# A change to a kernel

A Trainium2 kernel in raw Bass. Each change is traced through the code before it is run; then its result is given, and at the end why.

## The inputs

From the reference program:

~~~python
D_MODEL = 1024
BATCH = 1
SEQ = 512
DEPTH = 1
CHUNK = 64
DN_HEADS = 8
DN_HEAD_DIM = 128
DN_WIDTH = DN_HEADS * DN_HEAD_DIM
CONV_WIDTH = 4
AT_HEADS = 8
AT_HEAD_DIM = 64
AT_WIDTH = AT_HEADS * AT_HEAD_DIM
LEFT_CHUNKS = 8
BAND = LEFT_CHUNKS + 1
REL_CLIP = 256
N_EXPERTS = 64
TOP_K = 6
EXPERT_DIM = 256
SHARED_DIM = 256
ROUTED_SCALE = 2.5
MOE_BLOCK = 128
ALPHA = (2 * DEPTH) ** 0.25
BETA_INIT = (8 * DEPTH) ** -0.25
LN_EPS = 1e-5
RMS_EPS = 1e-6
L2_EPS = 1e-6
NEG_INF = -1e30
_IN_SPLITS = (DN_WIDTH, DN_WIDTH, DN_WIDTH, DN_WIDTH, DN_HEADS, DN_HEADS,
              AT_WIDTH, AT_WIDTH, AT_WIDTH, D_MODEL, D_MODEL)
IN_COLS = sum(_IN_SPLITS)
SPLIT_POINTS = tuple(int(v) for v in np.cumsum(_IN_SPLITS)[:-1])
kernel_name = "hybrid_deltanet_chunkattn_moe_deepnorm"
_drawn_inputs = setup_inputs
def setup_inputs(seed: int = 0) -> dict:
    key = jax.random.key(seed)
    ks = jax.random.split(key, 24)
    L, D = DEPTH, D_MODEL
    nrm = jax.random.normal
    dt = jnp.exp(jax.random.uniform(ks[4], (L, DN_HEADS)) * (math.log(0.1) - math.log(0.001))
                 + math.log(0.001))
    return {
        'x': nrm(ks[0], (BATCH, SEQ, D), jnp.float32),
        'w_in': nrm(ks[1], (L, D, IN_COLS), jnp.float32) * D ** -0.5,
        'conv_w': nrm(ks[2], (L, CONV_WIDTH, 3 * DN_WIDTH), jnp.float32) * CONV_WIDTH ** -0.5,
        'a_log': jnp.log(jax.random.uniform(ks[3], (L, DN_HEADS), jnp.float32, 1.0, 16.0)),
        'dt_bias': dt + jnp.log(-jnp.expm1(-dt)),
        'dn_norm_w': 1.0 + 0.02 * nrm(ks[5], (L, DN_HEAD_DIM), jnp.float32),
        'rel_table': 0.5 * nrm(ks[6], (L, AT_HEADS, 2 * REL_CLIP + 1), jnp.float32),
        'w_branch_a': nrm(ks[7], (L, DN_WIDTH, D), jnp.float32) * DN_WIDTH ** -0.5,
        'w_branch_b': nrm(ks[8], (L, AT_WIDTH, D), jnp.float32) * AT_WIDTH ** -0.5,
        'w_out': nrm(ks[9], (L, D, D), jnp.float32) * D ** -0.5 * BETA_INIT,
        'ln1_g': 1.0 + 0.02 * nrm(ks[10], (L, D), jnp.float32),
        'ln1_b': 0.02 * nrm(ks[11], (L, D), jnp.float32),
        'router_w': nrm(ks[12], (L, D, N_EXPERTS), jnp.float32) * D ** -0.5,
        'router_bias': 0.01 * nrm(ks[13], (L, N_EXPERTS), jnp.float32),
        'expert_w_gate_up': nrm(ks[14], (L, N_EXPERTS, D, 2 * EXPERT_DIM), jnp.float32) * D ** -0.5,
        'expert_w_down': nrm(ks[15], (L, N_EXPERTS, EXPERT_DIM, D), jnp.float32)
                         * EXPERT_DIM ** -0.5 * BETA_INIT,
        'shared_w_gate_up': nrm(ks[16], (L, D, 2 * SHARED_DIM), jnp.float32) * D ** -0.5,
        'shared_w_down': nrm(ks[17], (L, SHARED_DIM, D), jnp.float32) * SHARED_DIM ** -0.5 * BETA_INIT,
        'ln2_g': 1.0 + 0.02 * nrm(ks[18], (L, D), jnp.float32),
        'ln2_b': 0.02 * nrm(ks[19], (L, D), jnp.float32),
    }
def setup_inputs(seed=0):
    import zlib
    import numpy as np
    out = dict(_drawn_inputs(seed))
    spreads = {}
    factors = {'dn_norm_w': 2.776, 'ln2_g': 2.908, 'ln2_b': 2.842}
    for name, (base, spread) in spreads.items():
        noise = np.random.default_rng([zlib.crc32(name.encode()), seed]).standard_normal(out[name].shape)
        drawn = base * np.exp(spread * noise) if base else spread * noise
        out[name] = __import__('jax').numpy.asarray(drawn.astype(out[name].dtype))
    for name, factor in factors.items():
        out[name] = (out[name] * factor).astype(out[name].dtype)
    return out
~~~

## The kernel

This version passes the check below. Parts that the changes do not touch are left out, as marked.

~~~python
import itertools
from contextlib import ExitStack
import concourse.bass as bass
from concourse import mybir
F32 = mybir.dt.float32
F32R = mybir.dt.float32r
BF16 = mybir.dt.bfloat16
I32 = mybir.dt.int32
ALU = mybir.AluOpType
ACT = mybir.ActivationFunctionType
AX = mybir.AxisListType
P = 128
D = 1024
SEQ = 512
KC = D // P
TT = SEQ // P
HEADS = 8
CONV = 4
LEVELS = 7
# ... lines 20 to 25 left out
NE = 64
TOPK = 6
ED = 256
BLK = 64
NBLK = SEQ // BLK
MAXOVER = SEQ * TOPK // BLK
GROUP = 4
# ... lines 33 to 54 left out
class Memory:
    def __init__(self, nc, ctx):
        self.nc, self.ctx, self.allocated = nc, ctx, []
    def sb(self, name, shape, dt=F32):
        return self.ctx.enter_context(self.nc.sbuf_tensor(name, shape, dt))
    def sem(self, name):
        self.allocated.append(self.nc.alloc_semaphore(name))
        return self.allocated[-1]
# ... lines 63 to 66 left out
        mem = Memory(nc, ctx)
# ... lines 68 to 70 left out
def setup_phase(nc, mem, T, ps, x, w_in, conv_w, a_log, dt_bias, dn_norm_w):
# ... lines 72 to 88 left out
    ident, upper, ones = T["ident"], T["upper"], T["ones"]
    xs, xT, GT = T["x"], T["xT"], T["GT"]
# ... lines 91 to 96 left out
    with nc.Block() as block:
        @block.sync
        def _(sp):
            for t in range(TT):
                sp.dma_start(xs[:, t, :], x[0, t * P:(t + 1) * P, :]).then_inc(x_in[t], 16)
# ... lines 102 to 105 left out
        def _(pool):
            steps = 0
            nc.gpsimd.memset(ones[:, :], 1.0).then_inc(pool_step, 1)
            nc.gpsimd.memset(ident[:, :], 0.0).then_inc(pool_step, 1)
# ... lines 110 to 114 left out
            nc.gpsimd.affine_select(out=ident[:, :], in_=ident[:, :], compare_op=ALU.not_equal, fill=1.0,
                                    base=0, pattern=[[-1, P]], channel_multiplier=1).then_inc(const_ready, 1)
            nc.gpsimd.affine_select(out=upper[:, :], in_=ones[:, :], compare_op=ALU.is_ge, fill=0.0,
                                    base=0, pattern=[[1, P]], channel_multiplier=-1).then_inc(const_ready, 1)
            for l in range(LEVELS):
                b = 1 << l
                half = masks[:, l, :].rearrange("p (m r) -> p m r", r=2 * b)[:, :, b:2 * b]
                pool.wait_ge(pool_step, steps)
                nc.gpsimd.memset(half, 1.0).then_inc(pool_step, 1)
                pool.wait_ge(pool_step, steps + 1)
                nc.gpsimd.affine_select(out=half, in_=half, compare_op=ALU.is_ge, fill=0.0, base=0,
                                        pattern=[[-2 * b, P // (2 * b)], [0, b]],
                                        channel_multiplier=1).then_inc(pool_step, 1)
                pool.wait_ge(pool_step, steps + 2)
                nc.gpsimd.affine_select(out=half, in_=half, compare_op=ALU.is_ge, fill=0.0, base=b - 1,
                                        pattern=[[2 * b, P // (2 * b)], [0, b]],
                                        channel_multiplier=-1).then_inc(pool_step, 1)
                steps += 3
        @block.tensor
        def _(pe):
# ... lines 135 to 160 left out
            nc.tensor.transpose(ps[7][:, 0:96], cw_rows[:, :], ident[0:96, 0:96]).then_inc(cw_psum, 1)
# ... lines 162 to 173 left out
            nc.tensor.transpose(ps[7][0:HEADS * TT, 0:P], gw[:, 0, :], ident[:, :]).then_inc(gc_psum, 1)
# ... lines 175 to 202 left out
        def _(dve):
# ... lines 204 to 216 left out
            nc.vector.tensor_tensor(v(1), a_in, row(0), ALU.add).then_inc(gates_dve, 1)
# ... lines 218 to 221 left out
            nc.vector.tensor_scalar(gw[:, 3, :], gw[:, 3, :], 1.0, None, ALU.add).then_inc(gates_dve, 1)
            dve.wait_ge(gates_act, 4)
            nc.vector.scalar_tensor_tensor(out=gw[:, 2, :], in0=gw[:, 1, :], scalar=0.0, in1=gw[:, 5, :],
                                           op0=ALU.max, op1=ALU.add).then_inc(gates_dve, 1)
# ... lines 226 to 228 left out
            nc.vector.tensor_scalar(gw[:, 0, :], gw[:, 0, :], 1.0, None, ALU.add).then_inc(gates_dve, 1)
# ... lines 230 to 240 left out
            nc.vector.tensor_tensor(gw[:, 1, :], gw[:, 5, :], gw[:, 0, :], ALU.subtract).then_inc(gates_dve, 1)
            dve.wait_ge(gc_psum, 1)
            nc.vector.tensor_copy(T["gcT"][:, :], ps[7][0:HEADS * TT, 0:P]).then_inc(gc_ready, 1)
def delta_phase(nc, mem, T, ps, w_in, rel_table, rel_scratch, gc_rows, sums):
    S = mem.sem
# ... lines 246 to 267 left out
    y_ready = mem.sems("y_ready", LEVELS)
    z_psum = mem.sems("z_psum", LEVELS - 1)
# ... lines 270 to 288 left out
    ident, upper, masks = T["ident"], T["upper"], T["masks"]
# ... lines 290 to 322 left out
    on = mem.sb("on", [P, TT, P])
# ... lines 324 to 340 left out
    with nc.Block() as block:
# ... lines 342 to 387 left out
        def _(pe):
# ... lines 389 to 423 left out
            def body(h, fillers):
# ... lines 425 to 464 left out
                block_products(ps[6], lambda part, n: XT[part, n, :], lambda part, n: ident[part, part]).then_inc(x_psum, 1)
                fill(1)
                for l in range(1, LEVELS - 1):
# ... lines 468 to 475 left out
                    pe.wait_ge(y_ready[l], now)
# ... lines 477 to 480 left out
                    block_products(ps[2], lambda part, n: XT[part, n, :], lambda part, n: Y[part, n, :]).then_inc(z_psum[l], 1)
# ... lines 482 to 491 left out
                pe.wait_ge(y_ready[LEVELS - 1], now)
# ... lines 493 to 535 left out
        def _(pool):
            for part in halves:
                nc.gpsimd.tensor_copy(unit[part, :], ident[part, part]).then_inc(blocks_ready, 1)
# ... lines 539 to 560 left out
        def _(act):
# ... lines 562 to 582 left out
            def body(h, last):
# ... lines 584 to 600 left out
                for l in range(1, LEVELS - 1):
                    act.wait_ge(y_psum[l], now)
                    nc.scalar.copy(Y[:, :, :], packed(ps[7])).then_inc(y_ready[l], 1)
# ... lines 604 to 608 left out
                nc.scalar.copy(Y[halves[1], :, :], packed(ps[7], halves[1])).then_inc(y_ready[LEVELS - 1], 1)
# ... lines 610 to 638 left out
        def _(dve):
            def tap(g, k, head1, first=False):
# ... lines 641 to 648 left out
                else:
                    nc.vector.scalar_tensor_tensor(out=ch[:, g, k:SEQ], in0=bank[:, 0:SEQ - k], scalar=w,
                                                   in1=ch[:, g, k:SEQ], op0=ALU.mult, op1=ALU.add).then_inc(tap_done[g][k], 1)
# ... lines 652 to 673 left out
            def body(h, last):
# ... lines 675 to 683 left out
                nc.vector.tensor_scalar(co[:, 0, :], ssq[:, TT:2 * TT], L2_EPS, None, ALU.add).then_inc(coef[0], 1)
# ... lines 685 to 702 left out
                nc.vector.tensor_tensor(XT[:, :, :], all_packed(unit[:, :]), LO[:, 0, :, :], ALU.subtract).then_inc(xt_ready[0], 1)
# ... lines 704 to 713 left out
                nc.vector.tensor_scalar(qterm[:, :], ssq[:, 0:TT], RMS_EPS * P * P, RMS_EPS * P * P * L2_EPS,
                                        ALU.mult, ALU.add).then_inc(qterm_ready, 1)
                for l in range(1, LEVELS - 1):
                    dve.wait_ge(z_psum[l], now)
                    dve.wait_ge(x_ready[l - 1], now)
                    nc.vector.tensor_tensor(X[:, :, :], X[:, :, :], packed(ps[2]), ALU.subtract).then_inc(x_ready[l], 1)
                    dve.wait_ge(zt_psum[l], now)
                    dve.wait_ge(xt_ready[l - 1], now)
                    if l < LEVELS - 2:
                        nc.vector.tensor_tensor(XT[:, :, :], XT[:, :, :], packed(ps[3]), ALU.subtract).then_inc(xt_ready[l], 1)
                    else:
                        nc.vector.tensor_tensor(XF[halves[0], :, 0:HB], XT[halves[0], :, :], packed(ps[3], halves[0]),
                                                ALU.subtract)
                        nc.vector.tensor_tensor(XF[halves[1], :, HB:P], XT[halves[1], :, :], packed(ps[3], halves[1]),
                                                ALU.subtract).then_inc(xt_ready[l], 1)
# ... lines 729 to 738 left out
                for n in range(TT):
                    if n < TT - 1:
# ... lines 741 to 743 left out
                        else:
                            dve.wait_ge(s_ready[n - 1], now)
                            nc.vector.scalar_tensor_tensor(out=St[:, n % 2, :], in0=St[:, (n - 1) % 2, :],
                                                           scalar=hc[:, 4, n:n + 1], in1=ps[6][:, 0:P],
                                                           op0=ALU.mult, op1=ALU.add).then_inc(s_ready[n], 1)
# ... lines 749 to 753 left out
                nc.vector.tensor_tensor(osq[:, 1, :], osq[:, 0, :], qterm[:, :], ALU.add).then_inc(osum_ready, 1)
# ... lines 755 to 763 left out
def attention_phase(nc, mem, T, ps, w_in, w_a):
    S = mem.sem
# ... lines 766 to 780 left out
    ident, xT, aoT = T["ident"], T["xT"], T["aoT"]
# ... lines 782 to 795 left out
    with nc.Block() as block:
# ... lines 797 to 896 left out
        def _(act):
# ... lines 898 to 909 left out
            def weights(j, kt):
                for e in range(2):
# ... lines 912 to 915 left out
                    nc.scalar.copy(PT[:, kt % 2, e, kt * P:SEQ], ps[4 + e][:, kt * P:SEQ]).then_inc(pt_ready[e], 1)
# ... lines 917 to 940 left out
        def _(dve):
            def biased(j, n):
                L = (n + 1) * P
                count = TT * j + turn_of(n) + 1
                for e in range(2):
# ... lines 946 to 948 left out
                    nc.vector.tensor_tensor(rows_of(j, e, n), ps[2 + e][:, 0:L], bias[:, 2 * j + e, 0:L][:, ::-1],
                                            ALU.add).then_inc(sc_ready[e], 1)
# ... lines 951 to 975 left out
def mix_phase(nc, mem, T, ps, w_in, w_a, w_b, w_out, ln_g, ln_b, x1_rows, router_w, router_bias, ws_gu):
    at = T["at"]
# ... lines 978 to 983 left out
    st_done, ag_done, ln_ln, ln_rs, ln_m, ln_done = T["ln_sems"]
# ... lines 985 to 994 left out
    xs, xT, dnT, aoT, ident, upper, eps = (T[n] for n in ("x", "xT", "dnT", "aoT", "ident", "upper", "eps"))
    w_t, aoh, aol = T["w_t"], T["aoh"], T["aol"]
# ... lines 997 to 1001 left out
    g_row, b_row = (aoT[:, 2 * k:2 * k + 2, :].rearrange("p a n -> p (a n)") for k in range(2))
# ... lines 1003 to 1011 left out
    stats, mv, brow, top, topi, topf, place, tok, wk, wsum = (at(n, s, "end", o, dt) for n, s, o, dt in (
# ... lines 1013 to 1023 left out
    HALF = D // 2
    TURNS = KC // 2
    ROUND = 1.5 * 2.0 ** 23
    EACH = TOPK // PARTS
# ... lines 1028 to 1035 left out
    def sync(sp):
# ... lines 1037 to 1060 left out
        sp.dma_start(g_row, ln_g.partition_broadcast(P)).then_inc(ln_in, 16)
# ... lines 1062 to 1064 left out
        sp.wait_ge(prod, tile_of(TURNS - 1, 1, 1))
        load_out(wo_low, 0)
        T["load_gu"](sp, 2, 2)
        sp.wait_ge(prod, tile_of(TURNS - 1, 1, 2))
        T["load_gu"](sp, 0, 0)
        T["load_gu"](sp, 1, 1)
        sp.wait_ge(prod, tile_of(TURNS - 1, 1, 3))
# ... lines 1072 to 1079 left out
    def tensor(pe):
# ... lines 1081 to 1130 left out
        pe.wait_ge(merged, 2 * TURNS)
# ... lines 1132 to 1176 left out
    def scalar(act):
        def high(i, p, k, first=False):
# ... lines 1179 to 1182 left out
        def permute(t):
# ... lines 1184 to 1186 left out
            nc.scalar.copy(x_cols[t % 2].rearrange("p (c q) -> p c q", c=KC),
                           xs[:, t, :].rearrange("p (q c) -> p c q", c=KC)).then_inc(permuted, 1)
        def copy_x1(t, half):
            act.wait_ge(x1t_psum, 2 * t + half + 1)
            nc.scalar.copy(xT[:, half * KC // 2:(half + 1) * KC // 2, tile(t)],
                           ps[2 * t + half][:, :].rearrange("p (c n) -> p c n", n=P)).then_inc(x1t_ready, 1)
        def body(i, first=False, last=False):
# ... lines 1194 to 1205 left out
        body(0, first=True)
# ... lines 1207 to 1209 left out
        act.wait_ge(merged, 2 * TURNS)
        for t in range(TT):
            nc.scalar.preload_act_table_set(LN_EXP)
            act.wait_ge(ag_done, t + 1)
            nc.scalar.activation(mv[:, t, 2:3], mv[:, t, 1:2], ACT.Ln, bias=eps[:, 2:3]).then_inc(ln_ln, 1)
            act.wait_ge(ln_ln, t + 1)
            nc.scalar.activation(mv[:, t, 3:4], mv[:, t, 2:3], ACT.Exp, scale=-0.5).then_inc(ln_rs, 1)
# ... lines 1217 to 1222 left out
            nc.scalar.activation(score[:, t, :], ps[2 * t][:, 0:NE], ACT.Sigmoid).then_inc(sc_done, 1)
# ... lines 1224 to 1231 left out
    def gpsimd(pool):
        nc.gpsimd.tensor_copy(aoh[:, :, :].bitcast(F32R), aoT[:, :, :]).then_inc(aoh_ready, 1)
        pool.wait_ge(aoh_ready, 1)
        nc.gpsimd.tensor_tensor(aol[:, :, :].bitcast(F32R), aoT[:, :, :], aoh[:, :, :], ALU.subtract).then_inc(ao_split, 1)
        nc.gpsimd.iota(iota_e[:, :], pattern=[[1, P]], base=0, channel_multiplier=0,
                       allow_small_or_imprecise_dtypes=True).then_inc(gs, 1)
        nc.gpsimd.iota(tok[:, :], pattern=[[P, TT]], base=-int(OOB), channel_multiplier=1,
                       allow_small_or_imprecise_dtypes=True).then_inc(gs, 1)
        for h in range(4):
            of_h = spread[:, 16 * h:16 * h + 16].rearrange("p (l r) -> p l r", r=4)
            for r0, r1, first in ((h, 4, 0), (0, h, 16 * (4 - h))):
                if r0 < r1:
                    nc.gpsimd.iota(of_h[:, :, r0:r1], pattern=[[1, 4], [16, r1 - r0]], base=4 * h + first,
                                   channel_multiplier=0, allow_small_or_imprecise_dtypes=True).then_inc(gs, 1)
        nc.gpsimd.tensor_tensor(strict[:, :], upper[:, :], ident[:, :], ALU.subtract).then_inc(gs, 1)
# ... lines 1247 to 1249 left out
    def vector(dve):
# ... lines 1251 to 1255 left out
        def low(i, p, k, first=False):
# ... lines 1257 to 1259 left out
            nc.vector.tensor_tensor(w_lo[:, k % 2, 0:n, :].bitcast(F32R), full,
                                    w_hi[:, k % 2, 0:n, :], ALU.subtract).then_inc(lo_ready, 1)
        def body(i, last=False):
            for p in range(2):
# ... lines 1264 to 1272 left out
                nc.vector.tensor_tensor(mT[:, 2 * i + p, :], sg[:, p, 0, :], sg[:, p, 1, :], ALU.add).then_inc(merged, 1)
        def normalise(t):
            dve.wait_ge(mix_psum, t + 1)
            for half in range(2):
                of = slice(half * HALF, (half + 1) * HALF)
                nc.vector.scalar_tensor_tensor(out=xs[:, t, of], in0=xs[:, t, of], scalar=ALPHA, in1=ps[2 * t + half][:, :],
                                               op0=ALU.mult, op1=ALU.add).then_inc(z_done, 1)
            for half in range(2):
                dve.wait_ge(z_done, 2 * t + half + 1)
                nc.vector.bn_stats(stats[:, t, half, :], xs[:, t, half * HALF:(half + 1) * HALF]).then_inc(st_done, 1)
            dve.wait_ge(st_done, 2 * t + 2)
            nc.vector.bn_aggr(mv[:, t, 0:2], stats[:, t, :, :]).then_inc(ag_done, 1)
# ... lines 1285 to 1287 left out
            nc.vector.scalar_tensor_tensor(out=xs[:, t, :], in0=xs[:, t, :], scalar=mv[:, t, 0:1], in1=g_row,
                                           op0=ALU.subtract, op1=ALU.mult).then_inc(ln_m, 1)
            dve.wait_ge(ln_m, t + 1)
            dve.wait_ge(ln_rs, t + 1)
            nc.vector.scalar_tensor_tensor(out=xs[:, t, :], in0=xs[:, t, :], scalar=mv[:, t, 3:4], in1=b_row,
                                           op0=ALU.mult, op1=ALU.add).then_inc(ln_done, 1)
        def choose(t):
# ... lines 1295 to 1302 left out
            with nc.allow_low_precision(reason="zeros and ones"):
                nc.vector.tensor_reduce(M[:, t, :], hot[:, :, t, :].rearrange("p k e -> p e k"), AX.X,
                                        ALU.add).then_inc(m_ready if t == TT - 1 else rt, 1)
# ... lines 1306 to 1345 left out
        then(nc.vector.scalar_tensor_tensor(out=count[:, 2, :], in0=count[:, 2, :], scalar=float(NE), in1=iota_e[:, 0:NE],
                                            op0=ALU.add, op1=ALU.subtract))
        then(nc.vector.tensor_scalar(count[:, 2, :], count[:, 2, :], float(BLK), -float(BLK), ALU.mult, ALU.add))
        then(nc.vector.scalar_tensor_tensor(out=where[:, :, :], in0=pos, scalar=float(BLK),
                                            in1=count[:, 2:3, :].broadcast_to([P, TT, NE]), op0=ALU.is_ge, op1=ALU.mult))
# ... lines 1351 to 1354 left out
        then(nc.vector.scalar_tensor_tensor(out=at_k[:, 1, :, :], in0=chosen, scalar=float(BLK), in1=at_k[:, 0, :, :],
                                            op0=ALU.mult, op1=ALU.add))
        then(nc.vector.tensor_scalar(at_k[:, 2, :, :], at_k[:, 1, :, :], 31.5, 1.0 / BLK, ALU.subtract, ALU.mult))
        then(nc.vector.tensor_scalar(at_k[:, 2, :, :], at_k[:, 2, :, :], ROUND, ROUND, ALU.add, ALU.subtract))
        then(nc.vector.scalar_tensor_tensor(out=at_k[:, 3, :, :], in0=at_k[:, 2, :, :], scalar=-float(BLK),
                                            in1=at_k[:, 1, :, :], op0=ALU.mult, op1=ALU.add))
        dve.wait_ge(x1_out[0], 32)
        for part in range(PARTS):
            ks = slice(part * EACH, (part + 1) * EACH)
            of = [P, EACH, TT, BLK]
            nc.vector.tensor_tensor(in_list[:, ks, :, :],
                                    iota_e[:, :].unsqueeze(1).unsqueeze(1).broadcast_to([P, EACH, TT, P]),
                                    at_k[:, 2, ks, :].unsqueeze(3).broadcast_to([P, EACH, TT, P]), ALU.is_equal)
            then(nc.vector.tensor_tensor(work[:, ks, :, :], spread[:, :].unsqueeze(1).unsqueeze(1).broadcast_to(of),
                                         at_k[:, 3, ks, :].unsqueeze(3).broadcast_to(of), ALU.is_equal))
            nc.vector.tensor_tensor(held[:, ks, :, 0, :], work[:, ks, :, :],
                                    tok[:, :].unsqueeze(1).unsqueeze(3).broadcast_to(of), ALU.mult)
            nc.vector.tensor_tensor(held[:, ks, :, 1, :], work[:, ks, :, :],
                                    wk[:, ks, :].unsqueeze(3).broadcast_to(of), ALU.mult).then_inc(lists_ready, 1)
        nc.vector.memset(T["over_from"][:, 0:1], 0)
        nc.vector.tensor_copy(T["over_from"][:, 1:NE + 1], count[0:1, 1, :])
# ... lines 1376 to 1379 left out
        for a in range(2):
            part = slice(a * BLK, (a + 1) * BLK)
            mm = nc.vector.tensor_scalar(T["tok_idx"][part, :], ps[4][part, bass.ds(a, NE // 2, 2)], OOB, None, ALU.add)
        mm.then_inc(idx_ready, 1)
        nc.vector.tensor_scalar(T["tok_over"][:, :], ps[4][:, NE:LISTS], OOB, None, ALU.add).then_inc(idx_ready, 1)
        nc.vector.tensor_scalar(T["row_idx"][:, :], ps[4][:, 0:LISTS], 2.0, place[:, 0:1], ALU.mult, ALU.add).then_inc(idx_ready, 1)
# ... lines 1386 to 1390 left out
def experts_phase(nc, mem, T, ps, x1_rows, sums, w_down, ln_g, ln_b, out):
    STEPS = 2 * GROUP
    PAIRS = STEPS // 2
    TURNS = NE // STEPS
    SHARED_TURN = TURNS // 2
    gu_in, dn_in = T["gu_in"], T["dn_in"]
    at = T["at"]
# ... lines 1398 to 1400 left out
    xt_psum = mem.sems("ext_psum", STEPS)
    xt_ready = mem.sems("ext_ready", STEPS)
    gu_psum = mem.sems("gu_psum", GROUP)
    gate_ready = mem.sem("gate_ready")
    h_ready = mem.sems("h_ready", GROUP)
    h_psum = mem.sems("h_psum", GROUP)
    ht_ready = mem.sems("ht_ready", GROUP)
    y_psum = mem.sems("ey_psum", GROUP)
    y_ready = mem.sems("ey_ready", GROUP)
    col2_ready = mem.sems("col2_ready", GROUP)
    scattered = mem.sems("scattered", GROUP)
# ... lines 1412 to 1415 left out
    over_gu_psum, over_gate, over_h = mem.sem("over_gu_psum"), mem.sem("over_gate"), mem.sem("over_h")
    over_h_psum, over_ht, over_y_psum = mem.sem("over_h_psum"), mem.sem("over_ht"), mem.sem("over_y_psum")
    over_y, over_col2 = mem.sem("over_y"), mem.sem("over_col2")
    sd_psum, sd_done = mem.sem("sd_psum"), mem.sem("sd_done")
# ... lines 1420 to 1426 stand in the diff
    list_psum, idx_ready, first_col, sg_act = T["list_psum"], T["idx_ready"], mem.sem("first_col"), T["sg_act"]
    ident, wgu, wdn = T["ident"], T["wgu"], T["wdn"]
    tok_idx, tok_over, row_idx, slot_w, over_from = (T[n] for n in ("tok_idx", "tok_over", "row_idx", "slot_w", "over_from"))
    xg, col = T["xg"], T["col"]
# ... lines 1431 to 1433 left out
    y = at("expert_y", [P, GROUP, D // 2], "aoT")
    xgT = at("gathered_xT", [P, 2, KC, P], "av")
    gate_o, h_o, hT_o = (at(n, [P, P], "qkT", 512 * k) for k, n in enumerate(("over_gate", "over_hidden", "over_hiddenT")))
    col2, col_o, col2_o = (at(n, [P, w], "qkT", 1536 + 32 * k, I32) for k, (n, w) in enumerate(
        (("row_col", GROUP), ("over_tok_col", 1), ("over_row_col", 1))))
    ws_down = at("ws_down", [P, ED // P, D], "bias")
    xo = at("over_x", [BLK, D], "bias", 8192)
    parts = [slice(0, BLK), slice(BLK, P)]
    HALF = D // 2
    xs, eps = T["x"], T["eps"]
    shared = ps[5]
    even_sums = xg
# ... lines 1446 to 1451 stand in the diff
    def block_at(i, s):
        return s % GROUP, i * (STEPS // GROUP) + (s // GROUP + 1)
    def later_blocks(engine, i, s):
        return tuple(engine.value_load(over_from[0:1, bass.ds(STEPS * i + (s + k), 1)], min_val=0, max_val=MAXOVER)
                     for k in range(2))
    def sync(sp):
        with sp.Fori(1, NE // GROUP) as i:
            for s in range(GROUP + 1):
                if s < GROUP:
                    T["load_gu"](sp, s, GROUP * i + s, lambda: sp.wait_ge(h_psum[s], i))
                if s:
                    T["load_down"](sp, s - 1, GROUP * i + (s - 1), lambda: sp.wait_ge(y_psum[s - 1], i))
        for a in range(2):
# ... lines 1465 to 1475 stand in the diff
            sp.wait_ge(ln_done, TT + t + 1)
            sp.dma_start(out[0, t * P:(t + 1) * P, :], xs[:, t, :]).then_inc(out_done, 16)
        sp.wait_ge(out_done, 16 * TT)
    def gpsimd(pool):
        last_token, last_row = pool.to_reg(SEQ - 1), pool.to_reg(SUMS - 1)
        def gather(i, q):
            for a in range(2):
                pool.wait_ge(xt_psum[2 * q + a], i)
            nc.gpsimd.tensor_copy(col[:, q:q + 1], tok_idx[:, bass.ds(PAIRS * i + q, 1)]).then_inc(col_ready[q], 1)
            pool.wait_ge(blank, 1)
            pool.wait_ge(col_ready[q], i)
            nc.gpsimd.indirect_dma_start(
# ... lines 1488 to 1507 stand in the diff
                compute_op=ALU.add).then_inc(scattered[k], 16)
        def gather_later(j, now, first=False):
            copied = first_over_col if first else over_col
            nc.gpsimd.tensor_copy(col_o[:, :], tok_over[:, bass.ds(j, 1)]).then_inc(copied, 1)
# ... lines 1512 to 1517 left out
        def later(i, s, alone):
            start, end = later_blocks(pool, i, s)
            with pool.If(start < end):
                with pool.Fori(start, end) as j:
                    pool.wait_ge(over_xt_psum, j + 2)
                    gather_later(j + 2, j + 2)
                    if not alone:
                        before, then_ = block_at(i, s - 3)
                        pool.wait_ge(scattered[before], 16 * then_)
                    pool.wait_ge(over_y, j + 2)
                    nc.gpsimd.tensor_copy(col2_o[:, :], row_idx[:, bass.ds(j + NE, 1)]).then_inc(over_col2, 1)
                    pool.wait_ge(blank, 1)
                    pool.wait_ge(over_col2, j + 2)
                    nc.gpsimd.indirect_dma_start(
                        out=sums[(s + 1) % 2][:, :], out_offset=bass.IndirectOffsetOnAxis(ap=col2_o[:, :], axis=0),
                        in_=yo[:, :], in_offset=None, bounds_check=last_row, oob_is_err=False,
                        compute_op=ALU.add).then_inc(over_free, 16)
                    pool.wait_ge(over_free, 16 * j + 32)
        def turn(i, first=False, last=False):
            for s in range(STEPS):
# ... lines 1538 to 1544 stand in the diff
                out=xg[:, q, :], out_offset=None, in_=x1_rows[:, :],
                in_offset=bass.IndirectOffsetOnAxis(ap=col[:, q:q + 1], axis=0),
                bounds_check=last_token, oob_is_err=False).then_inc(gathered[q], 16)
        pool.wait_ge(list_psum, 1)
        nc.gpsimd.memset(xo[:, :], 0.0).then_inc(blank, 1)
# ... lines 1550 to 1559 left out
        pool.dma_start(yo[:, :], x1_rows[0:P, 0:D // 2]).then_inc(over_free, 16)
        nc.gpsimd.memset(blank_word[:, 1:2], 0.0).then_inc(over_y, 1)
        nc.gpsimd.memset(blank_word[:, 2:3], 0.0).then_inc(over_col2, 1)
        pool.wait_ge(over_xt_psum, 1)
        gather_later(1, 1)
# ... lines 1565 to 1580 stand in the diff
            if not first:
                before, then_ = (q - 1) % PAIRS, i + (q - 1) // PAIRS + 1
                pe.wait_ge(xt_ready[2 * before + a], then_)
            for c in range(KC // 2):
                chunk = a * KC // 2 + c
                mm = nc.tensor.transpose(ps[2 + a][:, c * P:(c + 1) * P], xg[:, q, chunk * P:(chunk + 1) * P], ident[:, :])
            mm.then_inc(xt_psum[2 * q + a], 1)
        def gate_up_products(bank, x, k, part):
            for c in range(KC):
                halves = wgu[k][:, c, :].rearrange("p (g n a) -> p a g n", g=2, a=2)
                for a in range(2):
                    mm = nc.tensor.matmul(bank[parts[a], 0:2 * P], x[:, c, part], halves[:, a, :, :],
                                          start=(c == 0), stop=(c == KC - 1))
            return mm
        def down_products(bank, hidden_t, k):
            for c in range(2):
                for a in range(2):
                    mm = nc.tensor.matmul(bank[parts[a], :], hidden_t[:, c * BLK:(c + 1) * BLK],
                                          wdn[k][:, c, a * (D // 2):(a + 1) * (D // 2)], start=(c == 0), stop=(c == 1))
            return mm
        def over_transposes(bank):
            nc.tensor.matmul(bank[:, 0:BLK], xo[:, 0:P], ident[0:BLK, 0:BLK], start=True, stop=True)
            for c in range(1, KC):
                mm = nc.tensor.transpose(bank[:, c * BLK:(c + 1) * BLK], xo[:, c * P:(c + 1) * P], ident[0:BLK, 0:BLK])
            mm.then_inc(over_xt_psum, 1)
        def later(i, s, last=False):
            k, now = block_at(i, s)
            a = (s + 1) % 2
            q = (s - 1) // 2 if last and s == STEPS - 1 else (s + 1) // 2
            start, end = later_blocks(pe, i, s)
            with pe.If(start < end):
                with pe.Fori(start, end) as j:
                    pe.wait_ge(over_y, j + 1)
                    pe.wait_ge(over_xt_ready, j + 1)
                    gate_up_products(shared, xoT, k, slice(0, BLK)).then_inc(over_gu_psum, 1)
# ... lines 1616 to 1619 left out
                    nc.tensor.transpose(shared[:, 0:P], h_o[:, :], ident[:, :]).then_inc(over_h_psum, 1)
# ... lines 1621 to 1624 left out
        def gate_up(i, s, first=False):
            k, now = block_at(i, s)
# ... lines 1627 to 1630 left out
            if not first:
                before, then_ = block_at(i, s - 2)
                pe.wait_ge(h_ready[before], then_)
            gate_up_products(ps[k % 2], xgT[:, s // 2 % 2, :, :], k, parts[s % 2]).then_inc(gu_psum[k], 1)
        def hidden(i, s, first=False):
            k, now = block_at(i, s)
            pe.wait_ge(h_ready[k], now)
            nc.tensor.transpose(ps[4][:, k % 2 * P:k % 2 * P + P], h[:, k % 2, :], ident[:, :]).then_inc(h_psum[k], 1)
        def down(i, s, first=False):
            k, now = block_at(i, s)
            pe.wait_ge(dn_in[k], 16 * now)
            pe.wait_ge(ht_ready[k], now)
            if not first:
                before, then_ = block_at(i, s - 2)
                pe.wait_ge(y_ready[before], then_)
            down_products(ps[6 + k % 2], hT[:, k % 2, :], k).then_inc(y_psum[k], 1)
        def shared_down(i, t):
            if t == 0:
                pe.wait_ge(ws_in, 16)
            before, then_ = block_at(i, t - 2)
            pe.wait_ge(y_ready[before], then_)
            for half in range(2):
                if half:
                    pe.wait_ge(sd_done, 2 * t + 1)
                for k in range(2):
                    mm = nc.tensor.matmul(ps[6 + t % 2][:, :], T["shared_hT"][:, k, t * P:(t + 1) * P],
                                          ws_down[:, k, half * HALF:(half + 1) * HALF],
                                          start=(k == 0), stop=(k == 1))
                mm.then_inc(sd_psum, 1)
        def turn(i, first=False, last=False, shared_too=False):
            for s in range(STEPS):
                gate_up(i, s, first and s < 2)
                if not (last and s >= STEPS - 2):
# ... lines 1664 to 1668 left out
                later(i, s, last)
                if shared_too and 0 < s <= TT:
                    pe.wait_ge(sd_done, 2 * s)
# ... lines 1672 to 1679 left out
        turn(0, first=True)
        with pe.Fori(1, SHARED_TURN) as i:
            turn(i)
        turn(SHARED_TURN, shared_too=True)
        with pe.Fori(SHARED_TURN + 1, TURNS - 1) as i:
# ... lines 1685 to 1690 stand in the diff
            with act.If(start < end):
                with act.Fori(start, end) as j:
                    act.wait_ge(over_gu_psum, j + 1)
                    nc.scalar.activation(gate_o[:, :], shared[:, 0:P], ACT.Silu).then_inc(over_gate, 1)
# ... lines 1695 to 1699 left out
        def turn(i, first=False):
            for s in range(STEPS):
                k, now = block_at(i, s)
                act.wait_ge(gu_psum[k], now)
                nc.scalar.activation(gate[:, k % 2, :], ps[k % 2][:, 0:P], ACT.Silu).then_inc(gate_ready, 1)
                if first and s == 0:
                    act.dma_start(ws_down[:, :, :], w_down.rearrange("(c p) n -> p c n", p=P)).then_inc(ws_in, 16)
                    act.dma_start(g_row[:, :], ln_g.partition_broadcast(P)).then_inc(ln_in, 16)
                    act.dma_start(b_row[:, :], ln_b.partition_broadcast(P)).then_inc(ln_in, 16)
                later(i, s)
                if not (first and s == 0):
                    b, then_ = block_at(i, s - 1)
                    act.wait_ge(y_psum[b], then_)
                    if not (first and s <= GROUP):
                        act.wait_ge(scattered[b], 16 * (then_ - 1))
                    nc.scalar.copy(y[:, b, :], ps[6 + b % 2][:, :]).then_inc(y_ready[b], 1)
                act.wait_ge(h_psum[k], now)
                nc.scalar.copy(hT[:, k % 2, :], ps[4][:, k % 2 * P:k % 2 * P + P]).then_inc(ht_ready[k], 1)
        turn(0, first=True)
        with act.Fori(1, TURNS) as i:
            turn(i)
        b, then_ = block_at(TURNS - 1, STEPS - 1)
        act.wait_ge(y_psum[b], then_)
        act.wait_ge(scattered[b], 16 * (then_ - 1))
        nc.scalar.copy(y[:, b, :], ps[6 + b % 2][:, :]).then_inc(y_ready[b], 1)
        nc.scalar.preload_act_table_set(LN_EXP)
        for t in range(TT):
            act.wait_ge(ag_done, TT + t + 1)
            nc.scalar.activation(mv[:, t, 2:3], mv[:, t, 1:2], ACT.Ln, bias=eps[:, 2:3]).then_inc(ln_ln, 1)
            act.wait_ge(ln_ln, TT + t + 1)
            nc.scalar.activation(mv[:, t, 3:4], mv[:, t, 2:3], ACT.Exp, scale=-0.5).then_inc(ln_rs, 1)
    def vector(dve):
# ... lines 1732 to 1740 left out
        def later(i, s):
            start, end = later_blocks(dve, i, s)
            with dve.If(start < end):
                with dve.Fori(start, end) as j:
                    dve.wait_ge(over_gate, j + 1)
                    weighted(h_o[:, :], gate_o[:, :], shared[:, P:2 * P], j + NE).then_inc(over_h, 1)
                    dve.wait_ge(over_xt_psum, j + 2)
                    copy_over_x(ps[2 + (s + 1) % 2])
        def turn(i, first=False, last=False, shared_too=False):
            for s in range(STEPS):
# ... lines 1751 to 1756 stand in the diff
                if first and s == 0:
                    dve.wait_ge(over_xt_psum, 1)
                    copy_over_x(shared)
                later(i, s)
                if shared_too and s < TT:
                    for half in range(2):
                        at = slice(half * HALF, (half + 1) * HALF)
                        dve.wait_ge(sd_psum, 2 * s + half + 1)
                        nc.vector.scalar_tensor_tensor(out=xs[:, s, at], in0=xs[:, s, at], scalar=ALPHA,
                                                       in1=ps[6 + s % 2][:, :], op0=ALU.mult,
                                                       op1=ALU.add).then_inc(sd_done, 1)
        for a in range(2):
            copy_x(0, 0, a)
        turn(0, first=True)
        with dve.Fori(1, SHARED_TURN) as i:
            turn(i)
        turn(SHARED_TURN, shared_too=True)
        with dve.Fori(SHARED_TURN + 1, TURNS - 1) as i:
            turn(i)
# ... lines 1776 to 1792 stand in the diff
                                           op0=ALU.mult, op1=ALU.add).then_inc(ln_done, 1)
    return sync, tensor, scalar, gpsimd, vector
def mix_and_experts_phase(nc, mem, T, ps, mix_args, experts_args):
    mix, experts = mix_phase(nc, mem, T, ps, *mix_args), experts_phase(nc, mem, T, ps, *experts_args)
# ... lines 1797 to 1817 left out
def program(nc, x, w_in, conv_w, a_log, dt_bias, dn_norm_w, rel_table, w_branch_a, w_branch_b, w_out, ln1_g, ln1_b,
            router_w, router_bias, expert_w_gate_up, expert_w_down, shared_w_gate_up, shared_w_down, ln2_g, ln2_b,
            out):
    with ExitStack() as ctx:
        mem = Memory(nc, ctx)
        ps = [ctx.enter_context(nc.psum_tensor(f"bank{i}", [P, 512], F32)) for i in range(8)]
        T = {
            "ident": mem.sb("ident", [P, P]),
# ... lines 1826 to 1829 left out
            "xT": mem.sb("xT", [P, KC, SEQ]),
# ... lines 1831 to 1847 left out
        T["dnT"] = front.sb("dnT", [P, HEADS, SEQ])
        region_aoT = nc.sbuf_base
        T["aoT"] = front.sb("aoT", [P, AHEADS // 2, SEQ])
        w_in, conv_w, rel_table = w_in[0], conv_w[0], rel_table[0]
        rel_scratch = nc.dram_tensor("rel_scratch", [AHEADS, SEQ + P], F32, kind="Internal").ap()
        gc_rows = nc.dram_tensor("gc_rows", [HEADS * TT, P], F32, kind="Internal").ap()
        x1_rows = nc.dram_tensor("x1_rows", [SEQ, D], F32, kind="Internal").ap()
# ... lines 1855 to 1872 left out
        parts = ctx.enter_context(ExitStack())
# ... lines 1874 to 1882 left out
        T["w_t"] = split.sb("w_tile", [P, 4 * KC, P])
        T["w_hi"], T["w_lo"] = split.sb("w_hi", [P, 2, KC, P]), split.sb("w_lo", [P, 2, KC, P])
        T["aoh"], T["aol"] = split.sb("aoh", [P, AW // P, SEQ]), split.sb("aol", [P, AW // P, SEQ])
        def at(name, shape, where, offset=0, dt=F32):
            return nc.alloc_sbuf_tensor_at(name, shape, dt, offset=region[where] + offset)
        T["at"] = at
        for n, before in zip(("w_hi", "w_lo", "aoh", "aol", "end"), ("w_t", "w_hi", "w_lo", "aoh", "aol")):
# ... lines 1890 to 1901 left out
        T["gu_in"], T["dn_in"] = mem.sems("gu_in", GROUP), mem.sems("dn_in", GROUP)
        T["gathered"] = mem.sems("gathered", GROUP)
        def load_gu(sp, s, e, free=None):
# ... lines 1905 to 1910 left out
        def load_down(sp, s, e, free=None):
# ... lines 1912 to 1919 left out
        T["ln_sems"] = [mem.sem(n) for n in ("st_done", "ag_done", "ln_ln", "ln_rs", "ln_m", "ln_done")]
# ... lines 1921 to 1946 left out
~~~

## The check

Each version is built for the chip and then run in the instruction-level simulator with its race detector on. The run must end, and the outputs must be finite and agree with the reference within bounds. A version can fail by a data race, a semaphore race, a deadlock, NaN or inf, wrong values, a read of memory that it has not written, or a refusal by the build. The simulator fills memory that was never written with NaN and refuses most reads of bytes that still belong to an earlier tile.

## Change 1, to the kernel above

~~~diff
--- before.py
+++ after.py
@@ -1420,7 +1420,8 @@
     over_free = mem.sem("over_free")
     over_added = mem.sem("over_added")
     sums_in = [mem.sems(f"sums_in{n}_", TT) for n in range(2)]
-    even_added, odd_added = mem.sem("even_added"), mem.sem("odd_added")
+    even_added, z_psum = mem.sem("even_added"), mem.sem("z_psum")
+    rows_ready, hot_ready = mem.sem("rows_ready"), mem.sem("hot_ready")
     ln_in = mem.sem("fln_in")
     st_done, ag_done, ln_ln, ln_rs, ln_m, ln_done = T["ln_sems"]
     out_done = mem.sem("out_done")
@@ -1446,6 +1447,11 @@
     odd_sums = T["xT"][:, :, :].rearrange("p (t a) n -> p t (a n)", t=TT)
     blank_word = at("blank_word", [P, 3], "qkT", 1632)
     g_row, b_row = at("ln2_g_row", [P, D], "w_t"), at("ln2_b_row", [P, D], "w_t", 4096)
+    DIRECT = 2
+    row_of = at("row_of", [P, SEQ], "w_t", 8192)
+    hot_row = at("hot_row", [P, DIRECT, SEQ], "w_t", 8192 + 4 * SEQ)
+    hot_at = at("hot_at", [P, DIRECT], "w_t", 8192 + 4 * SEQ * (DIRECT + 1))
+    z_banks = [(ps[2], ps[3]), (ps[0], ps[1]), (ps[4], ps[6]), (ps[2], ps[3])]
     stats = at("ln2_stats", [P, TT, 2, 6], "qkT", 1664)
     mv = at("ln2_mv", [P, TT, 4], "qkT", 1856)
     token_rows = [a.rearrange("(t p a) c -> t p (a c)", t=TT, p=P) for a in sums]
@@ -1465,11 +1471,11 @@
             sp.wait_ge(xt_psum[STEPS - 2 + a], TURNS)
         sp.wait_ge(over_added, 1)
         for k in (0, 2):
-            sp.wait_ge(scattered[k], 16 * NE // GROUP)
+            sp.wait_ge(scattered[k], 16 * (NE // GROUP - k // 2))
         for t in range(TT):
             sp.dma_start(even_sums[:, t, :], token_rows[0][t, :, :]).then_inc(sums_in[0][t], 16)
         for k in (1, 3):
-            sp.wait_ge(scattered[k], 16 * NE // GROUP)
+            sp.wait_ge(scattered[k], 16 * (NE // GROUP - k // 2))
         for t in range(TT):
             sp.dma_start(odd_sums[:, t, :], token_rows[1][t, :, :]).then_inc(sums_in[1][t], 16)
         for t in range(TT):
@@ -1488,20 +1494,15 @@
                 out=xg[:, q, :], out_offset=None, in_=x1_rows[:, :],
                 in_offset=bass.IndirectOffsetOnAxis(ap=col[:, q:q + 1], axis=0),
                 bounds_check=last_token, oob_is_err=False).then_inc(gathered[q], 16)
-        def scatter(i, s, alone=False, last=False):
+        def scatter(i, s, alone=False):
             k, now = block_at(i, s)
-            if last:
-                pool.wait_ge(scattered[k], 16 * (now - 1))
-            else:
-                pool.wait_ge(y_ready[k], now)
+            pool.wait_ge(y_ready[k], now)
             if not alone:
                 before, then_ = block_at(i, s - 2)
                 pool.wait_ge(scattered[before], 16 * then_)
             nc.gpsimd.tensor_copy(col2[:, k:k + 1], row_idx[:, bass.ds(STEPS * i + s, 1)]).then_inc(col2_ready[k], 1)
             pool.wait_ge(blank, 1)
             pool.wait_ge(col2_ready[k], now)
-            if last:
-                pool.wait_ge(y_ready[k], now)
             nc.gpsimd.indirect_dma_start(
                 out=sums[s % 2][:, :], out_offset=bass.IndirectOffsetOnAxis(ap=col2[:, k:k + 1], axis=0),
                 in_=y[:, k, :], in_offset=None, bounds_check=last_row, oob_is_err=False,
@@ -1538,7 +1539,7 @@
                 if s % 2 == 0 and not last:
                     gather(i + 1, s // 2)
                 later(i, s, first and s < 3)
-                if not (first and s == 0):
+                if not (first and s == 0) and not (last and s > STEPS - DIRECT):
                     scatter(i, s - 1, first and s < 3)
         def first_gather(q):
             nc.gpsimd.indirect_dma_start(
@@ -1565,16 +1566,14 @@
         turn(0, first=True)
         with pool.Fori(1, TURNS - 1) as i:
             turn(i)
+        for a in range(2):
+            nc.gpsimd.iota(row_of[parts[a], :], pattern=[[2, SEQ]], base=a, channel_multiplier=0,
+                           allow_small_or_imprecise_dtypes=True).then_inc(rows_ready, 1)
         turn(TURNS - 1, last=True)
         nc.gpsimd.memset(blank_word[:, 0:1], 0.0).then_inc(over_added, 1)
-        scatter(TURNS - 1, STEPS - 1, last=True)
         blocks = pool.value_load(over_from[0:1, NE:NE + 1], min_val=0, max_val=MAXOVER)
         pool.wait_ge(over_free, 16 * blocks + 16)
         pool.wait_ge(over_gathered, 16 * blocks + 32)
-        pool.wait_ge(sd_done, 2 * TT)
-        for t in range(TT):
-            pool.wait_ge(sums_in[0][t], 16)
-            nc.gpsimd.tensor_tensor(xs[:, t, :], xs[:, t, :], even_sums[:, t, :], ALU.add).then_inc(even_added, 1)
     def tensor(pe):
         def transposes(i, q, a, first=False):
             pe.wait_ge(gathered[q], 16 * i + 16)
@@ -1685,6 +1684,30 @@
             turn(i)
         turn(TURNS - 1, last=True)
         down(TURNS - 1, STEPS - 1)
+        def direct(t, n):
+            k, now = block_at(TURNS - 1, STEPS - DIRECT + n)
+            pe.wait_ge(y_ready[k], now)
+            for a in range(2):
+                nc.tensor.matmul(z_banks[t][a][:, :], hot_row[parts[a], n, t * P:(t + 1) * P], y[parts[a], k, :],
+                                 start=(n == 0), stop=False)
+        def sums_and_rest(t):
+            pe.wait_ge(sums_in[1][t], 16)
+            for a in range(2):
+                nc.tensor.matmul(z_banks[t][a][:, :], ident[:, :], odd_sums[:, t, a * HALF:(a + 1) * HALF], start=False, stop=False)
+            pe.wait_ge(even_added, t + 1)
+            for a in range(2):
+                mm = nc.tensor.matmul(z_banks[t][a][:, :], ident[:, :], xs[:, t, a * HALF:(a + 1) * HALF], start=False, stop=True)
+            mm.then_inc(z_psum, 1)
+        pe.wait_ge(hot_ready, 1)
+        for n in range(DIRECT):
+            for t in range(TT - 1):
+                direct(t, n)
+        for t in range(TT):
+            if t == TT - 1:
+                pe.wait_ge(ln_m, TT + 1)
+                for n in range(DIRECT):
+                    direct(t, n)
+            sums_and_rest(t)
     def scalar(act):
         def later(i, s):
             start, end = later_blocks(act, i, s)
@@ -1751,6 +1774,13 @@
                 k, now = block_at(i, s)
                 dve.wait_ge(gate_ready, STEPS * i + (s + 1))
                 weighted(h[:, k % 2, :], gate[:, k % 2, :], ps[k % 2][:, P:2 * P], STEPS * i + s).then_inc(h_ready[k], 1)
+                if last and s == 2:
+                    dve.wait_ge(rows_ready, 2)
+                    nc.vector.tensor_copy(hot_at[:, :], row_idx[:, NE - DIRECT:NE]).then_inc(rows_ready, 1)
+                    dve.wait_ge(rows_ready, 3)
+                    for n in range(DIRECT):
+                        mm = nc.vector.tensor_scalar(hot_row[:, n, :], row_of[:, :], hot_at[:, n:n + 1], None, ALU.is_equal)
+                    mm.then_inc(hot_ready, 1)
                 if not (last and s >= STEPS - 2):
                     q = s // 2 + 1
                     copy_x(i + q // PAIRS, q % PAIRS, s % 2)
@@ -1776,17 +1806,20 @@
         turn(TURNS - 1, last=True)
         dve.wait_ge(ln_in, 32)
         for t in range(TT):
-            dve.wait_ge(sums_in[1][t], 16)
-            dve.wait_ge(even_added, t + 1)
-            nc.vector.tensor_tensor(xs[:, t, :], xs[:, t, :], odd_sums[:, t, :], ALU.add).then_inc(odd_added, 1)
-            dve.wait_ge(odd_added, t + 1)
+            dve.wait_ge(sums_in[0][t], 16)
+            nc.vector.tensor_tensor(xs[:, t, :], xs[:, t, :], even_sums[:, t, :], ALU.add).then_inc(even_added, 1)
+        for t in range(TT):
+            dve.wait_ge(z_psum, t + 1)
             for half in range(2):
-                nc.vector.bn_stats(stats[:, t, half, :], xs[:, t, half * HALF:(half + 1) * HALF]).then_inc(st_done, 1)
+                nc.vector.bn_stats(stats[:, t, half, :], z_banks[t][half][:, :]).then_inc(st_done, 1)
             dve.wait_ge(st_done, 2 * (TT + t) + 2)
             nc.vector.bn_aggr(mv[:, t, 0:2], stats[:, t, :, :]).then_inc(ag_done, 1)
             dve.wait_ge(ag_done, TT + t + 1)
-            nc.vector.scalar_tensor_tensor(out=xs[:, t, :], in0=xs[:, t, :], scalar=mv[:, t, 0:1], in1=g_row[:, :],
-                                           op0=ALU.subtract, op1=ALU.mult).then_inc(ln_m, 1)
+            for half in range(2):
+                of = slice(half * HALF, (half + 1) * HALF)
+                mm = nc.vector.scalar_tensor_tensor(out=xs[:, t, of], in0=z_banks[t][half][:, :], scalar=mv[:, t, 0:1],
+                                                    in1=g_row[:, of], op0=ALU.subtract, op1=ALU.mult)
+            mm.then_inc(ln_m, 1)
             dve.wait_ge(ln_m, TT + t + 1)
             dve.wait_ge(ln_rs, TT + t + 1)
             nc.vector.scalar_tensor_tensor(out=xs[:, t, :], in0=xs[:, t, :], scalar=mv[:, t, 3:4], in1=b_row[:, :],
~~~

### Trace

1. The hunks in order.
- Semaphores: `odd_added` goes; `z_psum`, `rows_ready`, `hot_ready` come.
- New SBUF in region `w_t`: `row_of` at 8192, `hot_row` at 10240, `hot_at` at 14336. `z_banks` pairs banks (2,3), (0,1), (4,6), (2,3).
- sync: the waits on `scattered[2]` and `scattered[3]` drop from 256 to 240.
- `scatter` loses `last`.
- Pool `turn`: no scatter when `last and s > 6`.
- Pool: two iotas into `row_of`; the final scatter and the even adds are removed.
- PE: `direct` and `sums_and_rest` accumulate into `z_banks`.
- DVE last turn, s = 2: `hot_at`, then `hot_row`.
- DVE tail: even adds into `xs`; statistics and normalising read `z_banks`.

2. Scatter counts. STEPS = 8, TURNS = 8, and `block_at(7, s)` = (s % 4, 14 + s // 4 + 1). In the last turn s = 0..6 scatter blocks -1..5. Block 6 (k = 2, now 16) and block 7 (k = 3, now 16) are skipped. So `scattered[0]` and `[1]` reach 256, `[2]` and `[3]` reach 240. `16 * (16 - k // 2)` gives 256, 256, 240, 240, which agrees. ACT waits `scattered[b] >= 16 * (then_ - 1)` = 240 for blocks 6 and 7, a value reached by blocks 2 and 3 of the last turn.

3. New SBUF bytes. `g_row` takes 0..4095, `b_row` 4096..8191, `row_of` 8192..10239, `hot_row` 10240..14335, `hot_at` 14336..14343. `w_tile` is 32 × 128 × 4 = 16384 bytes, so all fit. The iotas stand after Pool's loop of turns, whose scatters wait on `y_ready`. That is downstream of PE's expert matmuls and so after the mix phase's reads of `w_t`. Whether expert weights alias this region is in lines left out.

4. `rows_ready`. Two Pool increments give 2. DVE waits for 2, adds 1, waits for 3. Each value has one possible set of increments, because DVE's increment follows its own wait for 2. The iotas write partitions 0..63 and 64..127, disjoint. Does the wait close a cycle? Pool's turn 6 needs `y_ready` of turn 6 and `later(6, s)`, none of it behind DVE's last turn at s = 2. `row_idx` was read by scatters long before, so it is written; columns 62 and 63 are blocks 6 and 7 of turn 7. The copy gives an fp32 pointer scalar, legal for `tensor_scalar`.

5. Values of `direct`. Partition p of half a holds `y` for sums row `row_idx[p]`. `token_rows` views a row as 2 × token + a, and `row_of` is 2j + a. So `hot_row[p, n, j]` is 1 where slot p belongs to token j. Empty slots match nothing and contribute zero times a finite `y`. The product puts half a of the output into bank a, the same as the scatter did. `start=(n == 0)` opens each bank once per tile.

6. PE operands in `direct`. For a = 0 both operands start at partition 0, with K = 64; for a = 1 they start at partition 64. These are two row tiles, and within one call they write different banks. Do different row tiles meet in one bank? Bank `z_banks[t][0]` gets row tile 0 only and `z_banks[t][1]` row tile 64 only, until `sums_and_rest` writes with all 128 rows. For t = 2 and n = 1 the write to bank 6 from row tile 64 is followed by t = 0's full matmuls into banks 2 and 3. The tightest case is t = 3: `direct(3, 1)` writes bank 2 (tile 0), then bank 3 (tile 64), and then full matmuls write banks 2 and 3, with only a wait on `sums_in[1][3]` between. The Trainium skill, TensorE, states that matmuls start and end in program order. PSUM — Partial Sum Buffer reports the collision for row tiles of one tiling mode. A 128-row matmul is a different mode, and here the Trainium skill does not say. This is a residual risk.

7. Earlier users of the banks, before `direct(t, 0)`, which waits `y_ready[2] >= 16`, ACT's copy of block 6 out of ps[6].
- ps[6]: that copy is the last read; closed by this wait. The write of `down(7, 6)` is earlier on PE and complete, since the copy followed it.
- ps[4]: the last read is ACT's `hT` copy for block 7. `down(7, 7)` waits `ht_ready[3] >= 16` before the direct work.
- ps[0], ps[1]: read by Silu and `weighted` for blocks 6 and 7. `hidden` waits `h_ready[k]`, and `weighted` waited on `gate_ready`, so both reads are complete.
- ps[2], ps[3]: the last `copy_x` is at s = 5 of the last turn, feeding `gate_up(7, 6)` and `(7, 7)`; the waits of `gate_up` are left out, but those products consume the copies. Does `copy_over_x(ps[2])` in `later(7, 7)` stay unordered? DVE runs it after `over_xt_psum >= j + 2`, and PE waits `over_xt_ready >= j + 1` at the top of a trip. On the printed lines alone, for the last trip, with expert 63 overflowing, the copy of j + 2 could still read ps[2] while `direct(0, 0)` writes it. The `q` line for `last and s == STEPS - 1` shows that a wait follows in the trip, in lines left out. The case also needs over 64 tokens on expert 63, against a mean of 48. `later(7, 6)` reads ps[3], and `weighted` of block 7 follows it on DVE, so `h_ready[3]` covers it.
- ps[7] stays out of `z_banks`, so ACT's last copy is undisturbed.

8. Reuse of banks 2 and 3 at t = 3. `pe.wait_ge(ln_m, TT + 1)` is met by tile 0's second normalising op, the last DVE read of those banks; the DVE queue is strict FIFO. Tile 0 needs `z_psum >= 1`, which PE gave earlier. No cycle forms.

9. `xs` and the sums. DVE adds `even_sums` after `sums_in[0][t]`; PE reads `xs` after `even_added >= t + 1`; DVE overwrites `xs` after `z_psum >= t + 1`, attached to the last matmul. The removed Pool wait on `sd_done` ordered the shared term before the add. Now both are on DVE, and PE's `pe.wait_ge(sd_done, 2 * s)` leads through later `gate_ready` waits back to DVE, which orders them. `odd_sums` is read after `sums_in[1][t]`. The even loads wait `xt_psum` and `over_added` as before. Overflow scatters are still closed by `over_free` inside `later`, ahead of the `over_added` memset.

10. DVE legality. `bn_stats` reads 512 fp32 from PSUM; the normalising op has one PSUM tensor input, an SBUF scalar and SBUF `g_row`. The two halves write disjoint columns. `ln_m` still gains one per tile, so `TT + t + 1` holds. DVE reads a bank pair only after its group ends, while PE works on other banks. `y[:, 3, :]` is read after `y_ready[3] >= 16`.

11. Weighing. Counts, values and most bank hand-overs close on printed lines. The riskiest new access is `direct(0, 0)` writing ps[2] and ps[3]. In the ordinary case it is closed by the `h_ready` wait in `hidden` and by `pe.wait_ge(y_ready[k], now)`. It is open only if expert 63 overflows and the unprinted lines do not cover it. The row-tile sequence of step 6 comes second. No fault is certain, so the forecast is a pass, with a data race as the likeliest alternative.

Verdict before the run: it passes the check (chance of passing: 62 in 100).

### Result

The version failed with a data race.

~~~text
RaceCondition: Serialization hazard (Pool instruction with Q7 core 0 writing SBUF partitions 64-79 then Pool instruction with Q7 core 4 writing SBUF partitions 64-79): the earlier instruction is Pool instruction #332 and engine Pool is only synchronized with Pool instructions through #329 when the current instruction issues; two Q7 cores both reading, or both writing, the same 16 SBUF partitions at the same time can corrupt data and hang the Pool engine (seen on trn2 hardware). Make the Pool engine wait for the earlier instruction's completion before it issues the current one.
Earlier instruction:
I-10206 :  PL Iota out=[dt.float32@row_of_2420_set+32768:[[512, 64], [1, 512]]] pattern=[[2, 512]] base=1 channel_multiplier=0  update:S[rows_ready]++1
Current instruction:
I-10266 :  PL TensorCopy wait:S[scattered1]>=224 out=[dt.int32@row_col_2412_set+3:[[4, 128], [1, 1]]] in=[dt.int32@row_idx_2357_set+55:[[116, 128], [1, 1]]]  update:S[col2_ready3]++1
~~~

## Trying a fix

The earlier instruction is the second added iota, `base=1`, on `row_of[parts[1], :]`. Cores count from the operand's start partition, so its core 0 writes partitions 64-79. The current one is the `col2` copy of `scatter(7, -1)`: source column 8 * 7 - 1 = 55, `col2_ready3`, `scattered1` >= 16 * 14 = 224. It spans 128 partitions, so its core 4 writes 64-79. Pool waits there on `y_ready[3]` and `scattered[1]`, never on `rows_ready`; only DVE waits for that, so Pool is synchronized through #329, not #332. Step 4 of the trace compared the iotas only with each other. Pool must wait for both iotas before its next compute instruction. The place right after them also covers the `col_o` copy in `later(7, 0)`, which a wait in the scatter would miss. The other printed Pool operands of this phase start at partition 0.

~~~diff
--- before.py
+++ after.py
@@ -1570,4 +1570,5 @@
             nc.gpsimd.iota(row_of[parts[a], :], pattern=[[2, SEQ]], base=a, channel_multiplier=0,
                            allow_small_or_imprecise_dtypes=True).then_inc(rows_ready, 1)
+        pool.wait_ge(rows_ready, 2)
         turn(TURNS - 1, last=True)
         nc.gpsimd.memset(blank_word[:, 0:1], 0.0).then_inc(over_added, 1)
~~~

The wait counts exactly the two iota increments, so both finish before Pool computes again. DVE's third increment follows its own wait for 2, so it is ordered after the counted ones, and the iotas wait on nothing later, so no cycle forms. The run stopped early in the last turn, so the accumulation from `hot_row`, the bank hand-overs and the new tail were untested and may hide a second fault. They close on the printed lines, which favours a pass. Chance of passing: 77 in 100.

The patched version passed the check.

The run confirms that a Pool wait for both iotas removes the reported hazard, and that the rest of the change passes the check; the patched version was not run on a chip. The wait holds Pool until the completions arrive, so it cures the fault. Given up is Pool's freedom to enter the last turn while the iotas run. A wait at the top of `turn`, for `last` alone, would serve equally. The try said that the bank hand-overs close on the printed lines. That went too far: if expert 63 overflows, the hand-over of ps[2] after `copy_over_x` in `later(7, 7)` rests on lines left out.

## Why change 1 failed

The deciding rule comes from the message: two cores must not both read, or both write, the same 16 partitions unordered, even in different tensors. The Trainium skill, GPSIMD Engine Reference, agrees that consecutive Pool instructions are no barrier between cores. In the kernel before the change no Pool instruction stood between Pool's loop of turns and the last turn. On trn2 whether the two cores meet depends on timing.

The trace in hindsight. Step 4 closed the iotas with "The iotas write partitions 0..63 and 64..127, disjoint." It assumed that a Pool instruction on other bytes could follow without a wait, and no step visited the next Pool instruction. The printed code showed both signs: `parts[1]` starts at partition 64, and no Pool wait on `rows_ready` stands between the iotas and the `tensor_copy` in `scatter`.

Step 11 therefore named the wrong access as riskiest. The counts of steps 2 and 3 recount correctly. The two residual risks, the row-tile sequence in step 6 and `copy_over_x` on ps[2] in step 7, stand unchanged in the patched version; the simulator did not report them, which settles nothing about the chip.

To carry over. When a change brings GPSIMD compute instructions with different start partitions near each other, count the cores from each operand's start. Where different cores both read, or both write, the same 16 partitions, in any tensor, check that Pool itself has an explicit drain between the two, or waits, before it issues the later instruction, on the earlier one's completion semaphore or on an increment ordered after that completion. A wait by another engine does not by itself order them.
